# A change to a kernel

A Trainium2 kernel in raw Bass. Each change is traced through the code before it is run; then its result is given, and at the end why.

## The inputs

From the reference program:

~~~python
D_MODEL = 1024
BATCH = 1
SEQ = 512
DEPTH = 1
RET_HEADS = 4
RET_DK = 64
RET_DV = 128
RET_CHUNK = 128
DSA_HEADS = 8
DSA_KV_HEADS = 2
DSA_HD = 64
IDX_HEADS = 8
IDX_HD = 64
TOPK_MAX = 256
Q_BLOCK = 128
N_EXPERTS = 32
TOP_K = 4
D_EXPERT = D_MODEL
SWIGLU_LIMIT = 7.0
SWIGLU_ALPHA = 1.702
MOE_BLOCK = 128
EPS = 1e-6
RET_W = RET_HEADS * RET_DV
DSA_W = DSA_HEADS * DSA_HD
MIX_W = RET_W + DSA_W
IN_SPLITS = (RET_HEADS * RET_DK,
             RET_HEADS * RET_DK,
             RET_W,
             RET_W,
             DSA_HEADS * DSA_HD,
             DSA_KV_HEADS * DSA_HD,
             DSA_KV_HEADS * DSA_HD,
             IDX_HEADS * IDX_HD,
             IDX_HD,
             IDX_HEADS)
IN_COLS = sum(IN_SPLITS)
kernel_name = 'hybrid_retention_dsa_moe_layer'
_drawn_inputs = setup_inputs
def setup_inputs(seed: int = 0) -> dict:
    key = jax.random.key(seed)
    ks = jax.random.split(key, 16)
    f32 = jnp.float32
    def nrm(k, shape, scale):
        return jax.random.normal(k, shape, f32) * scale
    return {
        'x': nrm(ks[0], (BATCH, SEQ, D_MODEL), 1.0),
        'c': nrm(ks[1], (BATCH, D_MODEL), 1.0),
        'ada_w': nrm(ks[2], (DEPTH, D_MODEL, 6 * D_MODEL), 0.5 * D_MODEL ** -0.5),
        'ada_b': nrm(ks[3], (DEPTH, 6 * D_MODEL), 0.02),
        'norm1_g': 1.0 + nrm(ks[4], (DEPTH, D_MODEL), 0.02),
        'w_in': nrm(ks[5], (DEPTH, D_MODEL, IN_COLS), D_MODEL ** -0.5),
        'mix_scale': 1.0 + nrm(ks[6], (DEPTH, MIX_W), 0.02),
        'w_o': nrm(ks[7], (DEPTH, MIX_W, D_MODEL), MIX_W ** -0.5),
        'norm2_g': 1.0 + nrm(ks[8], (DEPTH, D_MODEL), 0.02),
        'router_w': nrm(ks[9], (DEPTH, D_MODEL, N_EXPERTS), D_MODEL ** -0.5),
        'router_b': nrm(ks[10], (DEPTH, N_EXPERTS), 0.01),
        'w_gu': nrm(ks[11], (DEPTH, N_EXPERTS, D_MODEL, 2 * D_EXPERT), D_MODEL ** -0.5),
        'b_gu': nrm(ks[12], (DEPTH, N_EXPERTS, 2 * D_EXPERT), 0.01),
        'w_down': nrm(ks[13], (DEPTH, N_EXPERTS, D_EXPERT, D_MODEL), D_EXPERT ** -0.5),
        'b_down': nrm(ks[14], (DEPTH, N_EXPERTS, D_MODEL), 0.01),
        'final_g': 1.0 + nrm(ks[15], (D_MODEL,), 0.02),
    }
def setup_inputs(seed=0):
    import zlib
    import numpy as np
    out = dict(_drawn_inputs(seed))
    spreads = {}
    factors = {'norm1_g': 3.105,
     'mix_scale': 6.937,
     'norm2_g': 11.527,
     'router_b': 21.462,
     'b_gu': 43.538,
     'b_down': 180.167,
     'final_g': 22.802}
    for name, (base, spread) in spreads.items():
        noise = np.random.default_rng([zlib.crc32(name.encode()), seed]).standard_normal(out[name].shape)
        drawn = base * np.exp(spread * noise) if base else spread * noise
        out[name] = __import__('jax').numpy.asarray(drawn.astype(out[name].dtype))
    for name, factor in factors.items():
        out[name] = (out[name] * factor).astype(out[name].dtype)
    return out
~~~

## The kernel

This version passes the check below. Parts that the changes do not touch are left out, as marked.

~~~python
import math
from contextlib import ExitStack
import numpy as np
import concourse.bass as bass
from concourse import mybir
ALU = mybir.AluOpType
ACT = mybir.ActivationFunctionType
AX = mybir.AxisListType
F32 = mybir.dt.float32
F32R = mybir.dt.float32r
BF16 = mybir.dt.bfloat16
I32 = mybir.dt.int32
U32 = mybir.dt.uint32
P = 128
D = 1024
S = 512
T = S // P
KD = D // P
EPS = 1e-6
RH, RDV = 4, 128
AH, AG, HD = 8, 2, 64
IH = 8
N_SEL = min(256, S // 4)
E = 32
K = 4
FE = 1024
LIMIT, ALPHA = 7.0, 1.702
CAP = P
BLOCKS = S // CAP
OVER = (S * K) // (CAP + 1)
ITEMS = E + OVER
MASKED, TAKEN = -1.0e38, -3.0e38
UNSEEN = -1.0e30
LOG_G = [math.log1p(-2.0 ** (-5 - h)) for h in range(RH)]
# ... lines 35 to 46 stand in the diff
A_HT = A_VEC + 1
A_IK = A_HT + KD
# ... lines 49 to 57 left out
A_RK = A_RQ + 2
A_RV = A_RK + 2
# ... lines 60 to 66 left out
D_WO = D_QK + T * AH
AFTER_MIX = [f"o{t}{q}" for t in range(T - 1) for q in range(2)] + ["l0", "o30", "c0", "l1", "o31"]
AFTER_MIX += ["c1", "l2", "l3", "c2", "c3"]
D_ = {name: D_WO + n for n, name in enumerate(AFTER_MIX)}
# ... lines 71 to 75 left out
def build(nc, x, c, ada_w, ada_b, norm1_g, w_in, mix_scale, w_o, norm2_g, router_w, router_b,
# ... lines 77 to 80 left out
    w_gu, b_gu, w_down, b_down = w_gu[0], b_gu[0], w_down[0], b_down[0]
# ... lines 82 to 84 left out
    ctx = ExitStack()
    with ctx:
        def sb(name, shape, dt=F32):
# ... lines 88 to 98 stand in the diff
            v = area[:, at:at + n]
            if len(dims) == 2:
                v = v.rearrange("p (a b) -> p a b", a=dims[0])
            if len(dims) == 3:
                v = v.rearrange("p (a b c) -> p a b c", a=dims[0], b=dims[1])
            return v
# ... lines 105 to 120 left out
        RS_AT = [sum(RS_W[:m]) for m in range(T)]
# ... lines 122 to 135 left out
        xn2 = view(0, T, D)
        rw = view(4096, KD, E)
        lgt = view(4352, T, E)
# ... lines 139 to 153 stand in the diff
        b_part = view(14336, 3 * D // 2).bitcast(BF16)[0:96, :]
        ident = sb("ident", [P, P])
# ... lines 156 to 159 left out
        after = dist[:, P:2 * P]
# ... lines 161 to 171 left out
        modB = sb("modB", [P, 16])
        a1 = sb("a1", [P, KD])
        a2 = sb("a2", [P, KD])
        ss = sb("ss", [P, 16])
# ... lines 176 to 178 left out
        nmax = sb("nmax", [P, 4])
# ... lines 180 to 188 left out
        blk = sb("blk", [P, T * K])
        flag = sb("flag", [P, 1])
        pos = sb("pos", [P, 1])
# ... lines 192 to 206 stand in the diff
        x_hi = sb("x_hi", [P, KD, P], F32R)
        x_lo = sb("x_lo", [P, KD, P], F32R)
        g_vals, g_bias = ring[0:1, 4 * SLOT:5 * SLOT], ring[0:1, 5 * SLOT:6 * SLOT]
# ... lines 210 to 216 left out
        dst_i, tok_i = routes[:, 1632:1680].bitcast(I32), routes[:, 1680:1728].bitcast(I32)
        consts_ready, late_consts = sem("consts_ready"), sem("late_consts")
# ... lines 219 to 228 stand in the diff
        w_hi_ready, w_lo_ready, rg_half = sem("w_hi_ready"), sem("w_lo_ready"), sem("rg_half")
        wo_used = sem("wo_used")
        act_full, act_taken = sem("act_full"), sem("act_taken")
        dve_full, dve_taken = sem("dve_full"), sem("dve_taken")
# ... lines 233 to 241 left out
        g_bias_in, g_stored = sem("g_bias_in"), sem("g_stored")
# ... lines 243 to 247 left out
        x2_ready, xn2_ready, xn2_stored = sem("x2_ready"), sem("xn2_ready"), sem("xn2_stored")
# ... lines 249 to 252 left out
        lists_ready = sem("lists_ready")
# ... lines 254 to 264 stand in the diff
        diag_ready, sum_full, sum_taken = sem("diag_ready"), sem("sum_full"), sem("sum_taken")
        x3_ready, last_root, out_ready, out_done = (sem("x3_ready"), sem("last_root"),
                                                    sem("out_ready"), sem("out_done"))
        def slot(n):
            s = n % SLOTS
            return ring[:, s * SLOT:(s + 1) * SLOT]
        def wcols(n, width=256):
            return slot(n)[:, 0:KD * width].rearrange("p (k n) -> p k n", k=KD)
        def w_half(h):
            if h < 2:
                return wcols(LOAD_W[0], 136)[:, :, 128 * h:128 + 8 * h]
            return wcols(LOAD_W[h // 2])[:, :, (h % 2) * P:(h % 2 + 1) * P]
# ... lines 277 to 287 stand in the diff
        def half_done(h):
# ... lines 289 to 295 left out
        def abank(j):
            return bank[j % 3]
        def hbank(k):
# ... lines 299 to 308 stand in the diff
        def half_cols(n):
            return slice((n % 2) * 512, (n % 2) * 512 + 512)
        block = ctx.enter_context(nc.Block())
        @block.sync
        def _(sp):
            sp.dma_start(cs[:], c.rearrange("o (p k) -> p (o k)", p=P)).then_inc(small_in, 16)
            sp.dma_start(vec_in[0:48, :], ada_b.rearrange("o (j p) -> (o j) p", p=P)).then_inc(small_in, 16)
            sp.dma_start(vec_in[48:56, :], norm1_g.rearrange("o (j p) -> (o j) p", p=P)).then_inc(small_in, 16)
            sp.dma_start(vec_in[56:64, :], norm2_g.rearrange("o (j p) -> (o j) p", p=P)).then_inc(small_in, 16)
# ... lines 318 to 325 left out
            WIN_COLS = [None, 2304, 2560, 2048, None, None, 0, 256, 1024, 1280, 512, 768]
# ... lines 327 to 335 left out
            def w_in_load(i, n):
# ... lines 337 to 352 left out
                else:
                    at = WIN_COLS[i]
                    load(n, wcols(n), win[:, :, at:at + 256])
            for n, which in enumerate(SEQUENCE):
# ... lines 357 to 363 left out
                elif which == "B":
                    k, half = divmod(LOAD_B.index(n), 2)
                    load(n, slot(n), ada[:, k, 2048 * (half + 1):2048 * (half + 2)])
# ... lines 367 to 426 stand in the diff
                sp.dma_start(rows_of(t)[:, :, cols], y_dram[t * P * K:(t + 1) * P * K, cols]
                             .rearrange("(p k) d -> p k d", k=K)).then_inc(y_in[n], 16)
            for n in range(2 * T):
                t, cols = n // 2, half_cols(n)
                sp.wait_ge(out_ready, n + 1)
                sp.dma_start(out[t * P:(t + 1) * P, cols], xs[:, t, cols]).then_inc(out_done, 16)
            sp.wait_ge(out_done, 16 * 2 * T)
        @block.gpsimd
        def _(pool):
# ... lines 436 to 497 left out
            for t in range(T):
                pool.wait_ge(xn2_ready, t + 1)
                pool.dma_start(xn2_dram[t * P:(t + 1) * P, :], xn2[:, t, :]).then_inc(xn2_stored, 16)
            pool.wait_ge(xn2_stored, 16 * T)
            pool.wait_ge(lists_ready, 1)
            last_token, last_row = pool.to_reg(S - 1), pool.to_reg(S * K - 1)
            def gather():
# ... lines 505 to 540 stand in the diff
            steps = [0]
# ... lines 542 to 545 left out
            def copy(dst, src, scale=1.0):
                return nc.scalar.activation(dst, src, ACT.Copy, scale=scale)
            def affine(dst, src, scale, bias):
                return nc.scalar.activation(dst, src, ACT.Identity, scale=scale, bias=bias)
            a.wait_ge(small_in, 16 * 5)
            nc.scalar.activation(csig[:], cs[:], ACT.Sigmoid).then_inc(csig_ready, 1)
            for t in range(T):
# ... lines 553 to 558 stand in the diff
                copy(xn[:, t, :], xs[:, t, :], ri[:, t:t + 1]).then_inc(xn_ready, 1)
            j = A_VEC
            a.wait_ge(act_full, j + 1)
            copy(vecT[:], abank(j)[:, 0:72]).then_inc(act_taken, 1)
            def rest_scale(low, high):
                for n in B_POOL:
                    k, r = n // 2, LOAD_B[n]
                    if low < r < high:
                        a.wait_ge(landed[r % SLOTS], 16 * (r // SLOTS + 1))
# ... lines 568 to 689 left out
            def h2(t):
                for half in range(2):
                    j = A_H2 + 2 * t + half
                    a.wait_ge(act_full, j + 1)
                    for q in range(4):
                        k = 4 * half + q
                        last = affine(hT[:, k, t * P:(t + 1) * P], abank(j)[:, q * P:(q + 1) * P], a2[:, k:k + 1],
                                      modB[:, k:k + 1])
                    last.then_inc(act_taken, 1)
# ... lines 699 to 702 left out
            normal(2)
# ... lines 704 to 763 stand in the diff
                nc.scalar.activation(rt[:, t:t + 1], ss[:, t:t + 1], ACT.Sqrt, scale=1.0 / D,
                                     bias=epsc[:]).then_inc(last_root, 1)
        @block.tensor
        def _(pe):
# ... lines 768 to 1006 left out
            pe.transpose(bank[1][:, 0:P], tabT, ident[:]).then_inc(table_full, 1)
            pe.wait_ge(table_in, 2)
            pe.matmul(bank[2][:, 0:1], after, flag[:], start=True, stop=True).then_inc(table_full, 1)
            pe.wait_ge(table_in, 3)
            pe.matmul(bank[4][:, 0:16], tab, sel16[:], start=True, stop=True)
# ... lines 1012 to 1080 stand in the diff
                pe.wait_ge(y_in[n], 16)
                if n >= 4:
# ... lines 1083 to 1088 left out
        def _(v):
# ... lines 1090 to 1129 left out
            for k in range(KD):
# ... lines 1131 to 1137 left out
                tt(h_lo[:, k, :], h_whole[k], h_hi[:, k, :].bitcast(F32), ALU.subtract).then_inc(h_lo_ready, 1)
            for h in range(2, 10):
                w_lo_part(h)
            for n in range(3 * IH):
                t, h = 1 + n // IH, n % IH
                w = (t + 1) * P
                o = score[:, SC_AT[t]:SC_AT[t] + w]
                v.wait_ge(act_taken, A_SC + n + 1)
# ... lines 1146 to 1160 stand in the diff
                for r in range(N_SEL // 8):
# ... lines 1162 to 1315 left out
            lists(0, E).then_inc(lists_ready, 1)
            v.wait_ge(table_full, 1)
            done(nc.vector.tensor_copy(tab, bank[1][:, 0:P]))
# ... lines 1319 to 1379 stand in the diff
            last.then_inc(diag_ready, 1)
# ... lines 1381 to 1388 left out
            for n in range(2 * T):
                t, cols = n // 2, half_cols(n)
# ... lines 1391 to 1418 left out
~~~

## The check

Each version is built for the chip and then run in the instruction-level simulator with its race detector on. The run must end, and the outputs must be finite and agree with the reference within bounds. A version can fail by a data race, a semaphore race, a deadlock, NaN or inf, wrong values, a read of memory that it has not written, or a refusal by the build. The simulator fills memory that was never written with NaN and refuses most reads of bytes that still belong to an earlier tile.

## Change 1, to the kernel above

~~~diff
--- before.py
+++ after.py
@@ -35,12 +35,13 @@
 SLOPE = [2.0 ** (-8.0 * (h + 1) / AH) for h in range(AH)]
 W_IDX = (HD ** -0.5) * (IH ** -0.5)
 SLOT = 2048
-SLOTS, E_SLOTS = 6, 8
+SLOTS = 6
 SEQUENCE = "A" * 8 + "WWWBBBWBWBBW" + "BWBBW" * 2 + "BBWBWB" + "OOOO"
 LOAD_A, LOAD_W, LOAD_B, LOAD_O = [[n for n, m in enumerate(SEQUENCE) if m == which] for which in "AWBO"]
 assert [n % SLOTS for n in LOAD_O] == [0, 1, 2, 3]
 GU, DN = 8, 4
-HALVES = 2 * GU
+CHUNKS = GU + DN
+PARTS = 4
 HALF = SLOT // 2
 AHEAD = 4
 A_VEC = 0
@@ -88,11 +89,13 @@
             return ctx.enter_context(nc.sbuf_tensor(name, shape, dt))
         def sem(name):
             return ctx.enter_context(nc.semaphore(name))
-        bank = [ctx.enter_context(nc.psum_tensor(f"bank{i}", [P, 512], F32)) for i in range(8)]
+        banks = ctx.enter_context(nc.psum_tensor("bank", [P, 4096], F32))
+        bank = [banks[:, 512 * i:512 * i + 512] for i in range(8)]
         ring = sb("ring", [P, SLOTS * SLOT])
         xs = sb("xs", [P, T, D])
         AREA = 18440
         area = sb("area", [P, AREA])
+        area_at = nc.sbuf_base - 4 * AREA
         def view(at, *dims):
             n = int(np.prod(dims))
             assert at + n <= AREA, (at, dims)
@@ -139,15 +142,13 @@
         isq = view(4608, 2 * K, P)
         isl = view(5632, 2 * K, P)
         xg = view(16384, D)
-        xgT = view(1024, KD, P)
-        gc = view(2048, 2, 512)
-        uc = view(3072, 2, 512)
-        gu_ = view(4096, 2, 512)
-        sg = view(5120, 2, 512)
-        act = view(6144, D)
-        actT = view(7168, KD, P)
-        ys = view(8192, D)
-        diag = view(2048, T * (K - 1), P)
+        xgT = view(4608, KD, P)
+        gc = view(7680, D)
+        uc = view(11264, D)
+        ys = view(12288, D)
+        sg = view(13312, D)
+        act = view(17408, D)
+        diag = view(11264, T * (K - 1), P)
         g2_row = view(9216, D)
         fg_row = view(10240, D)
         b_raw = view(11264, 3 * D)
@@ -192,15 +193,21 @@
         sel16 = sb("sel16", [P, 16])
         hot96 = sb("hot96", [96, 48], BF16)
         over_i = sb("over_i", [1, 17], I32)
-        sel = sb("sel", [96, P], BF16)
+        sel_g, sel_d = sb("sel_g", [96, P], BF16), sb("sel_d", [96, P], BF16)
         gidx = sb("gidx", [P, 1], U32)
         sidx = sb("sidx", [P, 1], U32)
-        w_hi = sb("w_hi", [P, AHEAD, HALF], F32R)
-        w_lo = sb("w_lo", [P, AHEAD, HALF], F32R)
+        with ExitStack() as projecting:
+            w_hi = projecting.enter_context(nc.sbuf_tensor("w_hi", [P, AHEAD, HALF], F32R))
+            w_lo = projecting.enter_context(nc.sbuf_tensor("w_lo", [P, AHEAD, HALF], F32R))
+        e_hi = sb("e_hi", [P, PARTS, SLOT], F32R)
+        e_lo_at = [nc.sbuf_base, nc.sbuf_base + 4 * SLOT, area_at, area_at + 4 * SLOT]
+        e_lo = [nc.alloc_sbuf_tensor_at(f"e_lo{n}", [P, SLOT], F32R, offset=at) for n, at in enumerate(e_lo_at)]
+        act_hi = nc.alloc_sbuf_tensor_at("act_hi", [P, KD, P], F32R, offset=area_at + 4 * 5632)
+        act_lo = nc.alloc_sbuf_tensor_at("act_lo", [P, KD, P], F32R, offset=area_at + 4 * 6656)
         with ExitStack() as first:
             h_lo = first.enter_context(nc.sbuf_tensor("h_lo", [P, KD, S], F32R))
             h_hi = first.enter_context(nc.sbuf_tensor("h_hi", [P, KD, S], F32R))
-        ring_more = sb("ring_more", [P, (E_SLOTS - SLOTS) * SLOT])
+        ring_more = sb("ring_more", [P, 2 * SLOT])
         with ExitStack() as second:
             hT = second.enter_context(nc.sbuf_tensor("hT", [P, KD, S], F32))
             ro = hT[:, 0:4, :].rearrange("p t (h e) -> p t h e", h=RH)
@@ -219,10 +226,8 @@
         small_in, key_in, query_in = sem("small_in"), sem("key_in"), [sem("query_in0"), sem("query_in1")]
         x_in = [sem(f"x_in{t}") for t in range(T)]
         landed = [sem(f"landed{i}") for i in range(SLOTS)]
-        gu_in = [sem(f"gu_in{i}") for i in range(4)]
-        down_in = [sem(f"down_in{i}") for i in range(DN)]
-        hi_ready, lo_ready, half_used = sem("hi_ready"), sem("lo_ready"), sem("half_used")
-        down_used = sem("down_used")
+        raw_in = [sem(f"raw_in{i}") for i in range(SLOTS)]
+        hi_ready, lo_ready, chunk_used = sem("hi_ready"), sem("lo_ready"), sem("chunk_used")
         xhi_ready, xlo_ready = sem("xhi_ready"), sem("xlo_ready")
         ada_used = sem("ada_used")
         rest_scaled, rest_used = sem("rest_scaled"), [sem("rest_used_even"), sem("rest_used_odd")]
@@ -254,11 +259,14 @@
         gate_diff, gate_exp = sem("gate_diff"), sem("gate_exp")
         tables_ready, bias_in, bias_ready = sem("tables_ready"), sem("bias_in"), sem("bias_ready")
         gidx_ready, gathered = sem("gidx_ready"), sem("gathered")
-        sidx_ready, scattered, sel_ready = sem("sidx_ready"), sem("scattered"), sem("sel_ready")
-        turn_full, turn_taken = sem("turn_full"), sem("turn_taken")
+        sidx_ready, scattered = sem("sidx_ready"), sem("scattered")
+        sel_g_ready, sel_d_ready = sem("sel_g_ready"), sem("sel_d_ready")
+        g_bias_used, d_bias_used = sem("g_bias_used"), sem("d_bias_used")
+        xt_full, xt_taken, at_full = sem("xt_full"), sem("xt_taken"), sem("at_full")
+        ahi_ready, alo_ready = sem("ahi_ready"), sem("alo_ready")
         banks_free, gate_ready, sig_ready, act_ready = (sem("banks_free"), sem("gate_ready"),
                                                         sem("sig_ready"), sem("act_ready"))
-        prod_ready, y_ready = sem("prod_ready"), sem("y_ready")
+        prod_ready, y_ready, down_free = sem("prod_ready"), sem("y_ready"), sem("down_free")
         all_scattered = sem("all_scattered")
         last_rows_in = sem("last_rows_in")
         y_in = [sem(f"y_in{n}") for n in range(2 * T)]
@@ -277,11 +285,8 @@
         def split_half(parts, h):
             width = 8 if h == 1 else P
             return parts[:, h % AHEAD, 0:KD * width].rearrange("p (k n) -> p k n", k=KD)
-        def raw(w):
-            return ring[:, (w % 4) * SLOT:(w % 4 + 1) * SLOT]
-        def down_raw(q):
-            at = (4 + q) * SLOT
-            return ring[:, at:at + SLOT] if q < 2 else ring_more[:, at - SLOTS * SLOT:at - SLOTS * SLOT + SLOT]
+        def raw(s):
+            return ring[:, s * SLOT:(s + 1) * SLOT]
         QUERY = [A_AQ] + [A_VT + 1 + m for m in range(3)]
         HALF_PRODUCT = [A_IK, A_IW] + [A_IQ + m for m in range(4)] + [A_AK, A_AV] + QUERY
         HALF_PRODUCT += [A_RQ, A_RQ + 1, A_RK, A_RK + 1]
@@ -299,10 +304,26 @@
             return bank[1 + k % 7]
         def dbank(j):
             return bank[3] if j == D_RG + T - 1 else bank[4 + j % 3]
-        def wcols(n, width=256):
-            return slot(n)[:, 0:KD * width].rearrange("p (k n) -> p k n", k=KD)
-        def raw(w):
-            return slot(w % 4)
+        class Opening:
+            def __init__(self, i):
+                self.i, self.n0 = i, CHUNKS * i
+            def at(self, c):
+                return self.n0 + c
+            def raw_slot(self, c):
+                return (c + 4) % SLOTS
+            def landed(self, c):
+                s = self.raw_slot(c)
+                return raw_in[s], 16 * ((self.n0 + c + 4) // SLOTS + (1 if s >= 4 else 0))
+        class Later:
+            def __init__(self, i):
+                self.i = i
+            def at(self, c):
+                return self.i * CHUNKS + (c - DN)
+            def raw_slot(self, c):
+                return c % SLOTS
+            def landed(self, c):
+                s = c % SLOTS
+                return raw_in[s], self.i * 32 + 16 * (c // SLOTS + (1 if s >= 4 else 0))
         def rows_of(t):
             rows = ring[:, t * K * D:(t + 1) * K * D] if t < T - 1 else ring_more[:]
             return rows.rearrange("p (k d) -> p k d", k=K)
@@ -367,60 +388,55 @@
                 else:
                     i = LOAD_O.index(n)
                     load(n, slot(n).rearrange("p (k n) -> p k n", k=2), wo[:, 2 * i:2 * i + 2, :])
-            def gu_chunk(w, e):
-                half, k4, g = w // 4, (w // 2) % 2, w % 2
-                src = w_gu[e, 4 * k4 * P:(4 * k4 + 4) * P, g * FE + half * 512:g * FE + half * 512 + 512]
-                sp.dma_start(raw(w).rearrange("p (k n) -> p k n", k=4),
-                             src.rearrange("(k p) n -> p k n", p=P)).then_inc(gu_in[w % 4], 16)
-            def down_chunk(q, e):
-                src = w_down[e, 2 * q * P:(2 * q + 2) * P, :].rearrange("(k p) n -> p k n", p=P)
-                sp.dma_start(down_raw(q).rearrange("p (k n) -> p k n", k=2), src).then_inc(down_in[q], 16)
-            sp.wait_ge(g_stored, 16)
-            down_chunk(0, 0)
-            down_chunk(1, 0)
-            sp.wait_ge(act_full, A_RV + 2 * T)
-            down_chunk(2, 0)
-            down_chunk(3, 0)
-            for w in range(4):
-                if w < 3:
-                    sp.wait_ge(wo_used, w + 1)
-                else:
-                    sp.wait_ge(dve_full, D_["o31"] + 1)
-                gu_chunk(w, 0)
-            def gu_later(w, i, e):
-                sp.wait_ge(lo_ready, i * HALVES + (2 * (w - 4) + 2))
-                gu_chunk(w % GU, e)
-            def down_later(q, i, e):
-                sp.wait_ge(down_used, i * DN + (q + 1 - DN))
-                down_chunk(q, e)
-            def item(i, e, e_next, ahead):
-                gu_later(4, i, e)
-                gu_later(5, i, e)
+            def gu_chunk(period, c, e):
+                s = period.raw_slot(c)
+                sp.dma_start(raw(s), w_gu[e, c * P:(c + 1) * P, :]).then_inc(raw_in[s], 16)
+            def down_chunk(period, c, q, e):
+                s = period.raw_slot(c)
+                src = w_down[e, 2 * q * P:(2 * q + 2) * P, :].rearrange("(p k) n -> p k n", k=2)
+                sp.dma_start(raw(s).rearrange("p (k n) -> p k n", k=2), src).then_inc(raw_in[s], 16)
+            def raw_free(period, c):
+                sp.wait_ge(lo_ready, period.at(c) - (SLOTS - 1))
+            def opening(i, e):
+                period = Opening(i)
+                for c in range(GU):
+                    if i > 0 or c >= SLOTS:
+                        raw_free(period, c)
+                    elif c == 0:
+                        sp.wait_ge(g_stored, 16)
+                    elif 2 <= c < 5:
+                        sp.wait_ge(wo_used, c - 1)
+                    elif c == 5:
+                        sp.wait_ge(dve_full, D_["o31"] + 1)
+                    gu_chunk(period, c, e)
+            def steady(i, e, e_before):
+                period = Later(i)
+                for c in range(GU):
+                    raw_free(period, c)
+                    gu_chunk(period, c, e)
                 for q in range(DN):
-                    down_later(q, i, e)
-                gu_later(6, i, e)
-                gu_later(7, i, e)
-                for w in range(ahead):
-                    gu_later(w + GU, i, e_next)
-            for w in range(4, GU):
-                gu_later(w, 0, 0)
-            for w in range(4):
-                gu_later(w + GU, 0, 1)
-            with sp.Fori(1, E - 1) as i:
-                item(i, i, i + 1, 4)
+                    raw_free(period, GU + q)
+                    down_chunk(period, GU + q, q, e_before)
+            def closing(i, e_before):
+                period = Later(i)
+                for q in range(DN):
+                    raw_free(period, q)
+                    down_chunk(period, q, q, e_before)
+            opening(0, 0)
+            with sp.Fori(1, E) as i:
+                steady(i, i, i - 1)
+            closing(E, E - 1)
             sp.wait_ge(tables_ready, 1)
             n_over = sp.value_load(over_i[0:1, 16:17], min_val=0, max_val=OVER)
-            e32 = sp.value_load(over_i[0:1, 0:1], min_val=0, max_val=E - 1)
-            item(E - 1, E - 1, e32, 2)
             with sp.If(n_over > 0):
-                for w in range(2, 4):
-                    gu_later(w + GU, E - 1, e32)
-                with sp.Fori(E, ITEMS) as i:
+                e_first = sp.value_load(over_i[0:1, 0:1], min_val=0, max_val=E - 1)
+                opening(E, e_first)
+                with sp.Fori(E + 1, ITEMS) as i:
                     e = sp.value_load(over_i[0:1, bass.ds(i - E, 1)], min_val=0, max_val=E - 1)
-                    e_next = sp.value_load(over_i[0:1, bass.ds(i - (E - 1), 1)], min_val=0, max_val=E - 1)
-                    item(i, e, e_next, 4)
-                for w in range(2, 4):
-                    sp.wait_ge(gu_in[w], 16 * (2 * ITEMS + 1))
+                    e_before = sp.value_load(over_i[0:1, bass.ds(i - (E + 1), 1)], min_val=0, max_val=E - 1)
+                    steady(i, e, e_before)
+                e_last = sp.value_load(over_i[0:1, OVER - 1:OVER], min_val=0, max_val=E - 1)
+                closing(ITEMS, e_last)
             sp.wait_ge(all_scattered, 1)
             for n in range(2 * T):
                 t, cols = n // 2, half_cols(n)
@@ -505,36 +521,53 @@
                 pool.indirect_dma_start(out=xg, out_offset=None, in_=xn2_dram,
                                         in_offset=bass.IndirectOffsetOnAxis(ap=gidx[:, 0:1], axis=0),
                                         bounds_check=last_token, oob_is_err=False).then_inc(gathered, 16)
+            def choose_bias(sel, at, ready):
+                pool.tensor_copy(sel[:], hot96[:, at].broadcast_to((96, P))).then_inc(ready, 1)
             pool.tensor_copy(gidx[:].bitcast(I32), tok_i[:, 0:1]).then_inc(gidx_ready, 1)
             pool.wait_ge(gidx_ready, 1)
             gather()
             pool.sem_clear(gidx_ready)
-            pool.tensor_copy(sel[:], hot96[:, 0:1].broadcast_to((96, P))).then_inc(sel_ready, 1)
-            def item(i):
-                nxt = pool.snap(i + 1)
-                pool.wait_ge(turn_full, i * 4 + 2)
+            choose_bias(sel_g, slice(0, 1), sel_g_ready)
+            choose_bias(sel_d, slice(0, 1), sel_d_ready)
+            def bring(i, nxt):
+                pool.wait_ge(xt_full, i * 2 + 2)
                 pool.wait_ge(gathered, i * 16 + 16)
-                pool.tensor_copy(gidx[:].bitcast(I32), tok_i[:, bass.ds(nxt, 1)]).then_inc(gidx_ready, 1)
+                pool.tensor_copy(gidx[:].bitcast(I32), tok_i[:, nxt]).then_inc(gidx_ready, 1)
                 pool.wait_ge(gidx_ready, 1)
                 gather()
                 pool.sem_clear(gidx_ready)
-                pool.wait_ge(down_used, i * DN + 1)
-                pool.tensor_copy(sel[:], hot96[:, bass.ds(nxt, 1)].broadcast_to((96, P))).then_inc(sel_ready, 1)
-                pool.wait_ge(y_ready, i + 1)
-                pool.tensor_copy(sidx[:].bitcast(I32), dst_i[:, bass.ds(i, 1)]).then_inc(sidx_ready, 1)
+                pool.wait_ge(g_bias_used, i + 1)
+                choose_bias(sel_g, nxt, sel_g_ready)
+            def store(i, before, now):
+                pool.wait_ge(d_bias_used, i)
+                choose_bias(sel_d, now, sel_d_ready)
+                pool.wait_ge(y_ready, i)
+                pool.tensor_copy(sidx[:].bitcast(I32), dst_i[:, before]).then_inc(sidx_ready, 1)
                 pool.wait_ge(sidx_ready, 1)
                 pool.indirect_dma_start(out=y_dram,
                                         out_offset=bass.IndirectOffsetOnAxis(ap=sidx[:, 0:1], axis=0),
                                         in_=ys, in_offset=None,
                                         bounds_check=last_row, oob_is_err=False).then_inc(scattered, 16)
                 pool.sem_clear(sidx_ready)
-                pool.wait_ge(scattered, i * 16 + 16)
-            with pool.Fori(0, E) as i:
-                item(i)
+                pool.wait_ge(scattered, i * 16)
+            def opening(i):
+                bring(i, slice(i + 1, i + 2))
+            def steady(i):
+                nxt, before, now = pool.snap(i + 1), pool.snap(i - 1), pool.snap(i + 0)
+                bring(i, bass.ds(nxt, 1))
+                store(i, bass.ds(before, 1), bass.ds(now, 1))
+            def closing(i):
+                store(i, slice(i - 1, i), slice(i, i + 1))
+            opening(0)
+            with pool.Fori(1, E) as i:
+                steady(i)
+            closing(E)
             n_over = pool.value_load(over_i[0:1, 16:17], min_val=0, max_val=OVER)
             with pool.If(n_over > 0):
-                with pool.Fori(E, ITEMS) as i:
-                    item(i)
+                opening(E)
+                with pool.Fori(E + 1, ITEMS) as i:
+                    steady(i)
+                closing(ITEMS)
             nc.gpsimd.memset(sidx[:], 0).then_inc(all_scattered, 1)
         @block.scalar
         def _(a):
@@ -553,6 +586,7 @@
                 a.wait_ge(x_in[t], 16)
                 done(nc.scalar.activation(xn[:, t, :], xs[:, t, :], ACT.Square, accum_out=ss[:, t:t + 1]))
             a.wait_ge(consts_ready, 1)
+            copy(nmax[:, 0:1], ident[:, 0:1]).then_inc(down_free, 1)
             nc.scalar.activation(rt[:, 0:T], ss[:, 0:T], ACT.Sqrt, scale=1.0 / D, bias=epsc[:]).then_inc(rms_root, 1)
             a.wait_ge(rms_inv, 1)
             for t in range(T):
@@ -704,60 +738,82 @@
             h2(2)
             normal(3)
             h2(3)
-            def turn(u, dst, bank_no, scales=None):
-                a.wait_ge(turn_full, u + 1)
-                if scales is None:
-                    copy(dst, bank[bank_no][:].rearrange("p (k n) -> p k n", k=4)).then_inc(turn_taken, 1)
-                    return
-                for q in range(4):
-                    k = scales + q
-                    last = affine(dst[:, q, :], bank[bank_no][:, q * P:(q + 1) * P], a2[:, k:k + 1],
-                                  modB[:, k:k + 1])
-                last.then_inc(turn_taken, 1)
-            def hi(i, h):
-                w = h % HALVES // 2
-                if h % 2 == 0:
-                    a.wait_ge(gu_in[w % 4], i * 32 + (16 * (h // 8) + 16))
-                if h >= AHEAD:
-                    a.wait_ge(half_used, i * HALVES + (h + 1 - AHEAD))
-                copy(w_hi[:, h % AHEAD, :], raw(w)[:, (h % 2) * HALF:(h % 2 + 1) * HALF]).then_inc(hi_ready, 1)
-            def x_turn(u, n, bank_no, half):
-                turn(u, xgT[:, 4 * half:4 * half + 4, :], bank_no, 4 * half)
-                a.wait_ge(turn_taken, u + 1)
-                copy(x_hi[:, 4 * half:4 * half + 4, :], xgT[:, 4 * half:4 * half + 4, :]).then_inc(xhi_ready, 1)
-            def item(i):
-                def sigmoid(p):
-                    a.wait_ge(gate_ready, i * 2 + (p + 1))
-                    nc.scalar.activation(sg[:, p, :], gc[:, p, :], ACT.Sigmoid, scale=ALPHA).then_inc(sig_ready, 1)
-                for h in range(AHEAD, 12):
-                    hi(i, h)
-                sigmoid(0)
-                for h in range(12, HALVES + 3):
-                    hi(i, h)
-                turn(i * 4 + 2, actT[:, 0:4, :], 6)
-                sigmoid(1)
-                hi(i, HALVES + 3)
-                x_turn(i * 4 + 3, i * 2 + 2, 7, 0)
-                turn(i * 4 + 4, actT[:, 4:8, :], 6)
-                x_turn(i * 4 + 5, i * 2 + 3, 7, 1)
-                a.wait_ge(down_used, i * DN + DN)
-                a.wait_ge(sel_ready, i + 2)
-                copy(ys[:, 0:512], bank[4][:])
-                copy(ys[:, 512:1024], bank[5][:]).then_inc(y_ready, 1)
+            def hi(period, c):
+                a.wait_ge(*period.landed(c))
+                if period.i is not first or c >= PARTS:
+                    a.wait_ge(chunk_used, period.at(c) - (PARTS - 1))
+                copy(e_hi[:, c % PARTS, :], raw(period.raw_slot(c))).then_inc(hi_ready, 1)
+            def x_parts(i):
+                for half in range(2):
+                    a.wait_ge(xt_full, i * 2 + (half + 1))
+                    for q in range(4):
+                        k = 4 * half + q
+                        last = affine(xgT[:, k, :], bank[6 + half][:, q * P:(q + 1) * P], a2[:, k:k + 1],
+                                      modB[:, k:k + 1])
+                    last.then_inc(xt_taken, 1)
+                    a.wait_ge(xt_taken, i * 2 + (half + 1))
+                    copy(x_hi[:, 4 * half:4 * half + 4, :], xgT[:, 4 * half:4 * half + 4, :]).then_inc(xhi_ready, 1)
+            def act_parts(i):
+                for half in range(2):
+                    a.wait_ge(at_full, i * 2 + (half - 1))
+                    copy(act_hi[:, 4 * half:4 * half + 4, :],
+                         bank[6 + half].rearrange("p (k n) -> p k n", k=4)).then_inc(ahi_ready, 1)
+            def sigmoid(i):
+                a.wait_ge(gate_ready, i + 1)
+                nc.scalar.activation(sg, gc, ACT.Sigmoid, scale=ALPHA).then_inc(sig_ready, 1)
+            def rows_out():
+                copy(ys, banks[:, 2048:3072]).then_inc(y_ready, 1)
+            first = 0
+            def opening(i):
+                period, after = Opening(i), Later(i + 1)
+                for c in range(PARTS, GU):
+                    hi(period, c)
+                sigmoid(i)
+                x_parts(i + 1)
+                for c in range(PARTS):
+                    hi(after, c)
+            def steady(i):
+                period, after = Later(i), Later(i + 1)
+                act_parts(i)
+                for c in range(PARTS, CHUNKS):
+                    hi(period, c)
+                sigmoid(i)
+                x_parts(i + 1)
+                for c in range(3):
+                    hi(after, c)
+                a.wait_ge(chunk_used, i * CHUNKS + 8)
+                a.wait_ge(sel_g_ready, i + 2)
+                rows_out()
+                a.wait_ge(y_ready, i)
+                copy(ss[:, 0:1], ss[:, 1:2]).then_inc(down_free, 1)
+                hi(after, 3)
+            def closing(i):
+                act_parts(i)
+                a.wait_ge(chunk_used, i * CHUNKS)
+                a.wait_ge(scattered, (i - 1) * 16)
+                rows_out()
+                a.wait_ge(y_ready, i)
+                copy(ss[:, 0:1], ss[:, 1:2]).then_inc(down_free, 1)
             a.wait_ge(*half_done(W_HALVES - 1))
-            for h in range(AHEAD):
-                hi(0, h)
-            x_turn(0, 0, 6, 0)
-            x_turn(1, 1, 7, 1)
+            for c in range(PARTS):
+                hi(Opening(0), c)
+            x_parts(0)
             a.wait_ge(gate_diff, 1)
             nc.scalar.activation(gates[:], dgate[:], ACT.Exp).then_inc(gate_exp, 1)
             a.wait_ge(tables_ready, 1)
-            with a.Fori(0, E) as i:
-                item(i)
+            opening(0)
+            with a.Fori(1, E) as i:
+                steady(i)
+            closing(E)
+            first = None
             n_over = a.value_load(over_i[0:1, 16:17], min_val=0, max_val=OVER)
             with a.If(n_over > 0):
-                with a.Fori(E, ITEMS) as i:
-                    item(i)
+                for c in range(PARTS):
+                    hi(Opening(E), c)
+                opening(E)
+                with a.Fori(E + 1, ITEMS) as i:
+                    steady(i)
+                closing(ITEMS)
             for t in range(T):
                 a.wait_ge(x3_ready, 2 * t + 2)
                 done(nc.scalar.activation(rows_of(t)[:, 1, :], xs[:, t, :], ACT.Square, accum_out=ss[:, t:t + 1]))
@@ -1012,69 +1068,98 @@
             pe.matmul(bank[5][0:96, 0:16], q_mod, sel16[:], start=True, stop=True)
             pe.matmul(bank[4][0:1, 32:48], eid[:], sel16[:], start=True, stop=True)
             pe.matmul(bank[4][0:1, 48:49], ones[:, 0:1], flag[:], start=True, stop=True).then_inc(table_full, 1)
-            def turn(u, bank_no, src):
+            def x_turn(i, half):
                 for q in range(4):
-                    mm = pe.transpose(bank[bank_no][:, q * P:(q + 1) * P], src[:, q * P:(q + 1) * P], ident[:])
-                mm.then_inc(turn_full, 1)
-            def item(i):
-                pe.wait_ge(sel_ready, i + 1)
+                    k = 4 * half + q
+                    mm = pe.transpose(bank[6 + half][:, q * P:(q + 1) * P], xg[:, k * P:(k + 1) * P], ident[:])
+                mm.then_inc(xt_full, 1)
+            def act_turn(i, half):
+                pairs = act.rearrange("p (q f k) -> p q k f", q=DN, k=2)
+                pe.wait_ge(xt_taken, i * 2 + (half + 1))
+                for q in range(4):
+                    mm = pe.transpose(bank[6 + half][:, q * P:(q + 1) * P], pairs[:, 2 * half + q // 2, q % 2, :],
+                                      ident[:])
+                mm.then_inc(at_full, 1)
+            def gate_up(period):
+                i = period.i
+                pe.wait_ge(sel_g_ready, i + 1)
                 pe.wait_ge(xlo_ready, i * 2 + 2)
-                for p in range(2):
-                    pe.wait_ge(banks_free, i * 2 + (p + 1))
-                    gb, ub = bank[2 * p], bank[2 * p + 1]
-                    pe.matmul(gb[:], sel[:], b_part[:, p * 512:p * 512 + 512], start=True, stop=False)
-                    pe.matmul(ub[:], sel[:], b_part[:, 1024 + p * 512:1536 + p * 512], start=True, stop=False)
-                    for h in range(8 * p, 8 * p + 8):
-                        w = h // 2
-                        pe.wait_ge(lo_ready, i * HALVES + (h + 1))
-                        for k in range(2):
-                            kk = 4 * ((w // 2) % 2) + 2 * (h % 2) + k
-                            o = (gb, ub)[w % 2][:]
-                            hi = w_hi[:, h % AHEAD, k * 512:(k + 1) * 512]
-                            lo = w_lo[:, h % AHEAD, k * 512:(k + 1) * 512]
-                            pe.matmul(o, x_hi[:, kk, :], hi, start=False, stop=False)
-                            pe.matmul(o, x_hi[:, kk, :], lo, start=False, stop=False)
-                            mm = pe.matmul(o, x_lo[:, kk, :], hi, start=False, stop=(kk == KD - 1))
-                        mm.then_inc(half_used, 1)
-                pe.wait_ge(act_ready, i * 2 + 1)
-                pe.wait_ge(turn_taken, i * 4 + 1)
-                turn(i * 4 + 2, 6, act[:, 0:512])
+                if i is not 0:
+                    pe.wait_ge(banks_free, i)
+                for b in range(4):
+                    mm = pe.matmul(bank[b][:], sel_g[:], b_part[:, b * 512:b * 512 + 512], start=True, stop=False)
+                mm.then_inc(g_bias_used, 1)
+                for c in range(GU):
+                    pe.wait_ge(lo_ready, period.at(c) + 1)
+                    for b in range(4):
+                        cols = slice(b * 512, b * 512 + 512)
+                        hi, lo = e_hi[:, c % PARTS, cols], e_lo[c % PARTS][:, cols]
+                        pe.matmul(bank[b][:], x_hi[:, c, :], hi, start=False, stop=False)
+                        pe.matmul(bank[b][:], x_hi[:, c, :], lo, start=False, stop=False)
+                        mm = pe.matmul(bank[b][:], x_lo[:, c, :], hi, start=False, stop=(c == GU - 1))
+                    mm.then_inc(chunk_used, 1)
+            def down(period, c0):
+                i = period.i
+                pe.wait_ge(sel_d_ready, i)
+                pe.wait_ge(down_free, i)
+                for q in range(2):
+                    mm = pe.matmul(bank[4 + q][:], sel_d[:], b_part[:, 2048 + q * 512:2560 + q * 512], start=True,
+                                   stop=False)
+                mm.then_inc(d_bias_used, 1)
+                pe.wait_ge(alo_ready, i * 2)
+                for n in range(DN):
+                    c = c0 + n
+                    pe.wait_ge(lo_ready, period.at(c) + 1)
+                    for k in range(2):
+                        kk = 2 * n + k
+                        for q in range(2):
+                            cols = slice(k * D + q * 512, k * D + q * 512 + 512)
+                            hi, lo = e_hi[:, c % PARTS, cols], e_lo[c % PARTS][:, cols]
+                            pe.matmul(bank[4 + q][:], act_hi[:, kk, :], hi, start=False, stop=False)
+                            pe.matmul(bank[4 + q][:], act_hi[:, kk, :], lo, start=False, stop=False)
+                            mm = pe.matmul(bank[4 + q][:], act_lo[:, kk, :], hi, start=False, stop=(kk == KD - 1))
+                    mm.then_inc(chunk_used, 1)
+            def opening(i):
+                gate_up(Opening(i))
                 pe.wait_ge(gathered, i * 16 + 32)
-                pe.wait_ge(turn_taken, i * 4 + 2)
-                turn(i * 4 + 3, 7, xg[:, 0:512])
                 for half in range(2):
-                    pe.wait_ge(turn_taken, i * 4 + 3 + 2 * half)
-                    if half == 0:
-                        for q in range(2):
-                            pe.matmul(bank[4 + q][:], sel[:], b_part[:, 2048 + q * 512:2560 + q * 512], start=True,
-                                      stop=False)
-                    for c4 in range(2):
-                        wq = 2 * half + c4
-                        pe.wait_ge(down_in[wq], i * 16 + 16)
-                        w = down_raw(wq).rearrange("p (k n) -> p k n", k=2)
-                        for k in range(2):
-                            kk = 4 * half + 2 * c4 + k
-                            for q in range(2):
-                                mm = pe.matmul(bank[4 + q][:], actT[:, kk, :], w[:, k, q * 512:(q + 1) * 512],
-                                               start=False, stop=(kk == KD - 1))
-                        mm.then_inc(down_used, 1)
-                    if half == 0:
-                        pe.wait_ge(act_ready, i * 2 + 2)
-                        turn(i * 4 + 4, 6, act[:, 512:1024])
-                        pe.wait_ge(turn_taken, i * 4 + 4)
-                        turn(i * 4 + 5, 7, xg[:, 512:1024])
+                    if i == 0:
+                        pe.wait_ge(xt_taken, half + 1)
+                    else:
+                        pe.wait_ge(alo_ready, i * 2 + (half - 1))
+                    x_turn(i + 1, half)
+            def steady(i):
+                period = Later(i)
+                pe.wait_ge(act_ready, i)
+                act_turn(i, 0)
+                act_turn(i, 1)
+                gate_up(period)
+                pe.wait_ge(gathered, i * 16 + 32)
+                for half in range(2):
+                    pe.wait_ge(alo_ready, i * 2 + (half - 1))
+                    x_turn(i + 1, half)
+                down(period, GU)
+            def closing(i):
+                pe.wait_ge(act_ready, i)
+                act_turn(i, 0)
+                act_turn(i, 1)
+                down(Later(i), 0)
             pe.wait_ge(gathered, 16)
             pe.wait_ge(table_in, 1)
-            turn(0, 6, xg[:, 0:512])
-            turn(1, 7, xg[:, 512:1024])
+            x_turn(0, 0)
+            x_turn(0, 1)
             pe.wait_ge(bias_ready, 1)
             pe.wait_ge(tables_ready, 1)
-            with pe.Fori(0, E) as i:
-                item(i)
+            opening(0)
+            with pe.Fori(1, E) as i:
+                steady(i)
+            closing(E)
             n_over = pe.value_load(over_i[0:1, 16:17], min_val=0, max_val=OVER)
             with pe.If(n_over > 0):
-                with pe.Fori(E, ITEMS) as i:
-                    item(i)
+                opening(E)
+                with pe.Fori(E + 1, ITEMS) as i:
+                    steady(i)
+                closing(ITEMS)
             pe.wait_ge(diag_ready, 1)
             for n in range(2 * T):
                 t = n // 2
@@ -1146,15 +1231,21 @@
                 stt(out=o, in0=rel[:, n % 3, 0:w], scalar=iw[:, t, h:h + 1],
                     in1=future[:, S - w:S] if h == 0 else o, op0=ALU.mult, op1=ALU.add).then_inc(rel_added, 1)
                 v.wait_ge(rel_added, n + 1)
-            def lo(i, h):
-                v.wait_ge(hi_ready, i * HALVES + (h + 1))
-                w = h % HALVES // 2
-                tt(w_lo[:, h % AHEAD, :], raw(w)[:, (h % 2) * HALF:(h % 2 + 1) * HALF],
-                   w_hi[:, h % AHEAD, :].bitcast(F32), ALU.subtract).then_inc(lo_ready, 1)
-            def x_rest(n, half):
-                v.wait_ge(xhi_ready, n + 1)
-                at = slice(4 * half, 4 * half + 4)
-                tt(x_lo[:, at, :], xgT[:, at, :], x_hi[:, at, :].bitcast(F32), ALU.subtract).then_inc(xlo_ready, 1)
+            def lo(period, c):
+                v.wait_ge(hi_ready, period.at(c) + 1)
+                tt(e_lo[c % PARTS][:], raw(period.raw_slot(c)), e_hi[:, c % PARTS, :].bitcast(F32),
+                   ALU.subtract).then_inc(lo_ready, 1)
+            def x_rest(i):
+                for half in range(2):
+                    v.wait_ge(xhi_ready, i * 2 + (half + 1))
+                    at = slice(4 * half, 4 * half + 4)
+                    tt(x_lo[:, at, :], xgT[:, at, :], x_hi[:, at, :].bitcast(F32), ALU.subtract).then_inc(xlo_ready, 1)
+            def act_rest(i):
+                for half in range(2):
+                    v.wait_ge(ahi_ready, i * 2 + (half - 1))
+                    at = slice(4 * half, 4 * half + 4)
+                    tt(act_lo[:, at, :], bank[6 + half].rearrange("p (k n) -> p k n", k=4),
+                       act_hi[:, at, :].bitcast(F32), ALU.subtract).then_inc(alo_ready, 1)
             for t in range(1, T):
                 w = (t + 1) * P
                 o = score[:, SC_AT[t]:SC_AT[t] + w]
@@ -1319,61 +1410,69 @@
             done(nc.vector.tensor_reduce(pos[:], tab, AX.X, ALU.max))
             done(ts(flag[:], pos[:], 0.0, None, ALU.is_gt))
             nc.vector.memset(flag[0:E, :], 0.0).then_inc(table_in, 1)
-            lo(0, 0)
+            lo(Opening(0), 0)
             v.wait_ge(table_full, 2)
             done(nc.vector.tensor_copy(pos[:], bank[2][:, 0:1]))
             ts(sel16[:], iota_p[:, 0:16], pos[:, 0:1], flag[:, 0:1], ALU.is_equal, ALU.mult).then_inc(table_in, 1)
             tt(dgate[:], top8[:, :, 0:K], top8[:, :, 0:1].broadcast_to((P, T, K)), ALU.subtract).then_inc(gate_diff, 1)
-            lo(0, 1)
+            lo(Opening(0), 1)
             v.wait_ge(table_full, 3)
             done(nc.vector.tensor_copy(dstf[:, E:48], bank[4][:, 0:16]))
             done(nc.vector.tensor_copy(hot96[:, E:48], bank[5][0:96, 0:16]))
             done(nc.vector.tensor_copy(over_i[:], bank[4][0:1, 32:49]))
-            for scratch in (pos, blk):
-                nc.vector.memset(scratch[:], 0.0).then_inc(banks_free, 1)
             lists(E, 48).then_inc(tables_ready, 1)
-            lo(0, 2)
-            lo(0, 3)
-            for half in range(2):
-                x_rest(half, half)
+            v.wait_ge(xn2_stored, 16 * T)
+            lo(Opening(0), 2)
+            lo(Opening(0), 3)
+            x_rest(0)
             v.wait_ge(gate_exp, 1)
             done(nc.vector.tensor_reduce(ss[:, 0:T], gates[:], AX.X, ALU.add))
             done(nc.vector.reciprocal(ri[:, 0:T], ss[:, 0:T]))
             done(tt(gates[:], gates[:], ri[:, 0:T].unsqueeze(2).broadcast_to((P, T, K)), ALU.mult))
-            def item(i):
-                def clip_gate(p):
-                    v.wait_ge(half_used, i * HALVES + 8 * (p + 1))
-                    ts(gc[:, p, :], bank[2 * p][:], LIMIT, None, ALU.min).then_inc(gate_ready, 1)
-                    ts(uc[:, p, :], bank[2 * p + 1][:], LIMIT, -LIMIT, ALU.min, ALU.max).then_inc(banks_free, 1)
-                def product(p):
-                    v.wait_ge(banks_free, i * 2 + (p + 3))
-                    stt(out=gu_[:, p, :], in0=uc[:, p, :], scalar=1.0, in1=gc[:, p, :], op0=ALU.add,
-                        op1=ALU.mult).then_inc(prod_ready, 1)
-                def activation(p):
-                    v.wait_ge(prod_ready, i * 2 + (p + 1))
-                    v.wait_ge(sig_ready, i * 2 + (p + 1))
-                    tt(act[:, p * 512:(p + 1) * 512], gu_[:, p, :], sg[:, p, :], ALU.mult).then_inc(act_ready, 1)
-                for h in range(AHEAD, 11):
-                    lo(i, h)
-                clip_gate(0)
-                lo(i, 11)
-                product(0)
-                lo(i, 12)
-                activation(0)
-                for h in range(13, HALVES + 3):
-                    lo(i, h)
-                clip_gate(1)
-                product(1)
-                lo(i, HALVES + 3)
-                activation(1)
-                for half in range(2):
-                    x_rest(i * 2 + 2 + half, half)
-            with v.Fori(0, E) as i:
-                item(i)
+            def clip(i, full):
+                v.wait_ge(chunk_used, full)
+                ts(gc, banks[:, 0:1024], LIMIT, None, ALU.min).then_inc(gate_ready, 1)
+                ts(uc, banks[:, 1024:2048], LIMIT, -LIMIT, ALU.min, ALU.max).then_inc(banks_free, 1)
+            def swiglu(i):
+                v.wait_ge(banks_free, i + 1)
+                stt(out=uc, in0=uc, scalar=1.0, in1=gc, op0=ALU.add, op1=ALU.mult).then_inc(prod_ready, 1)
+                v.wait_ge(prod_ready, i + 1)
+                v.wait_ge(sig_ready, i + 1)
+                tt(act, uc, sg, ALU.mult).then_inc(act_ready, 1)
+            def opening(i):
+                period, after = Opening(i), Later(i + 1)
+                for c in range(PARTS, GU):
+                    lo(period, c)
+                clip(i, period.at(GU))
+                swiglu(i)
+                x_rest(i + 1)
+                for c in range(PARTS):
+                    lo(after, c)
+            def steady(i):
+                period, after = Later(i), Later(i + 1)
+                lo(period, 4)
+                lo(period, 5)
+                act_rest(i)
+                for c in range(6, CHUNKS - 1):
+                    lo(period, c)
+                clip(i, period.at(GU))
+                lo(period, CHUNKS - 1)
+                swiglu(i)
+                x_rest(i + 1)
+                for c in range(PARTS):
+                    lo(after, c)
+            opening(0)
+            with v.Fori(1, E) as i:
+                steady(i)
+            act_rest(E)
             n_over = v.value_load(over_i[0:1, 16:17], min_val=0, max_val=OVER)
             with v.If(n_over > 0):
-                with v.Fori(E, ITEMS) as i:
-                    item(i)
+                for c in range(PARTS):
+                    lo(Opening(E), c)
+                opening(E)
+                with v.Fori(E + 1, ITEMS) as i:
+                    steady(i)
+                act_rest(ITEMS)
             for t in range(T):
                 for k in range(K - 1):
                     last = ts(diag[:, t * (K - 1) + k, :], ident[:], gates[:, t, k:k + 1], None, ALU.mult)
~~~

### Trace

1. Hunks in order.
   - Constants: `SLOTS=6`, `CHUNKS=12`, `PARTS=4`.
   - PSUM becomes one tensor with `bank[i]` as slices; `area_at` is recorded.
   - Area views move: `xgT`, `gc`, `uc`, `ys`, `sg`, `act`, `diag`.
   - `sel` splits in two; `w_hi`/`w_lo` are released and `e_hi`, `e_lo`, `act_hi`, `act_lo` placed.
   - Semaphores: `raw_in`, `chunk_used`, `down_free`, `at_full`, `ahi_ready`, `alo_ready` and others.
   - Classes `Opening` and `Later` give chunk numbers and slots.
   - SP, Pool, ACT and PE bodies become opening, steady and closing; the DVE body becomes opening, steady and a last `act_rest`. The DVE tail, which writes `diag`, is context.

2. Placement outside the area. `w_hi` and `w_lo` held 2 x 4 x 1024 x 4 = 32768 bytes; `e_hi` holds 4 x 2048 x 4 = 32768 in their place. `h_lo` therefore keeps its start. `e_lo[0]` and `e_lo[1]` cover the next 16384 bytes, which are also `h_lo` and later `ring_more`. The first `lo` waits for `hi_ready`, and the first `hi` follows `a.wait_ge(*half_done(W_HALVES - 1))`, so the projections are done. `ring_more` is loaded only after `all_scattered`.

3. Area words, one by one.
   - `e_lo[2]`, `e_lo[3]`: 0 to 4096, over `xn2`; `v.wait_ge(xn2_stored, 16 * T)` precedes `lo(Opening(0), 2)`.
   - `xgT`: 4608 to 5632, over `isq`. The last reader of `isq` is in left-out lines.
   - `act_hi`: 5632 to 6656; `act_lo`: 6656 to 7680; `gc`: 7680 to 8704.
   - `uc`: 11264 to 12288; `ys`: 12288 to 13312; `sg`: 13312 to 14336; `b_part`: 14336 to 15872; `xg`: 16384 to 17408; `act`: 17408 to 18432, below 18440.
   - `diag`: T * (K - 1) * P = 12 x 128 = 1536 words, so 11264 to 12800. The last 512 words lie inside `ys`. This is taken up in step 9.

4. Chunk numbers. Opening(0) gives 0 to 7. Later(1).at(0) = 12 - 4 = 8, and c = 11 gives 19; Later(2) starts at 20. Closing, Later(32), gives 380 to 383; Opening(32) starts at 384 and Later(33) at 392. There is no gap.
   Landing counts: slot 4 at c = 0 expects 16 * (4//6 + 1) = 16, and at c = 6 expects 32. Slot 0 at c = 2 expects 16, Later(1) c = 0 expects 32, c = 6 expects 48. Closing slot 0 expects 1024, with 1 + 62 + 1 = 64 loads made. Opening(32) slot 4 expects 16 * 65, with 2 + 62 before it. All agree, and each slot reload waits for the prior subtraction through `raw_free`.

5. Could ACT and PE lock up? In steady(1), `hi(after, 0..2)` wait for `chunk_used` 17, 18, 19. The wait for `rows_out` is 20, the end of down. PE reaches that from chunks 4 to 11 of the same period, all split beforehand, so it can proceed. `down_free` is 1 from the early copy; steady(1) makes it 2; steady(31) makes it 32, which closing(32) requires; closing makes it 33 for steady(33). `banks_free` before Opening(32) is 32, as asked. `sel_d_ready` counts 2 after the initial choice and store(1), and down(i) asks for i. No cycle appears.

6. Does `act_hi` change under down? `act_parts(i)` waits for `at_full`, raised by transposes that PE issues after the previous down. The TensorE page says matmuls complete in program order, so those reads are over. `x_hi` is protected likewise by `xt_full` after `gate_up`. Banks 6 and 7: `x_turn` waits `alo_ready`, and `act_turn` waits `xt_taken`. ACT and DVE touch bank 6 one after the other through `ahi_ready`.

7. Bias and layout. `b_part` columns 0 to 2047 match banks 0 to 3, gate then up. The down rows `(p k)` give row 256q + 2p + k, and `pairs` takes feature 256q + 2f + k. The product matches. `act` is rewritten only in `swiglu`, after `clip` has waited for PE to pass its transposes.

8. `ys` during the loop: steady `rows_out` waits `sel_g_ready` at i + 2, which Pool raises in bring(i), after store(i - 1) ended with `pool.wait_ge(scattered, i * 16)` for that i. Closing uses `a.wait_ge(scattered, (i - 1) * 16)`. ACT's overwrites of `ys` are ordered against the scatters.

9. Now the `diag` write. Without overflow items DVE runs `act_rest(E)`, whose last wait is `v.wait_ge(ahi_ready, ...)` at 2 * 32 + 0 = 64. It then loads `n_over`, skips the If and goes straight to `last = ts(diag[:, t * (K - 1) + k, :], ident[:], ...)`. With overflow items the same follows `act_rest(ITEMS)`. The hunk is contiguous there, so no left-out wait stands between.
   Blocks 8 to 11 (t = 2, k = 2, and t = 3) start at 11264 + 8 * 128 = 12288, the first word of `ys`. On ACT, closing waits for `chunk_used` and writes `copy(ys, banks[:, 2048:3072])`. PE can finish that down only after `alo_ready` from this very `act_rest`.
   Is DVE ordered after that copy or its scatter? It would need a wait such as one for `y_ready` or `all_scattered`; it waits for neither. Is ACT ordered after `diag`? It waits for `chunk_used`, `scattered` and `y_ready`; `diag_ready` is not among them. Two engines write the same 512 words with nothing between them, and the scatter DMA reads those words as well.

10. Was this overlap there before? The old `diag` covered 2048 to 3584, over `gc` and `uc`, DVE's own buffers, with `ys` at 8192. The hazard comes from the new addresses. In likely timing DVE finishes the twelve small writes while PE is still doing the four down chunks, so `ys` would then also replace `diag` blocks 8 to 11. That value error is a consequence of the same overlap.

11. Weighing. Semaphore counts, slots and space close. `isq` under `xgT` rests on unseen lines. The `diag` write against the last `ys` copy is unordered on every schedule, with or without overflow items, and the race detector should report it before outputs are compared. Wrong values would rank second. The forecast is a data race between DVE's `diag` and ACT's `ys` or its scatter.

Verdict before the run: it fails with a data race (chance of passing: 4 in 100).

### Result

The version failed with a data race.

~~~text
RaceCondition: Single-core race (core 0)
WRITE(area) without proper synchronization with prior op READ(area) that updates scattered to 496, but this WRITE only waited on scattered >= 480. The prior op is SDMA packets on SWDGE queue 0 (qPoolDynamic) engines 0,1,2,3,4,5,6,7,8,9,10,11,12,13,14,15 (#81 on engine 0).
Prior Instruction I-735 :  PL DMACopy wait:S[sidx_ready]>=1 out=[dt.float32@expert_rows_set:[[1024, 2048], [1, 1024]]] in=[dt.float32@area_set+12288:[[18440, 128], [1, 1024]], dt.uint32@sidx_set:[[1, 128], [1, 1]], R[Pool_val_2047_673]] queue=qPoolDynamic mode=Copy oob_is_err=False cce_op=AluOpType.bypass single_packet=False ant_dge_precooked=False  update:S[scattered]+=16
Current Instruction I-5509 : DVE TensorScalarPtr out=[dt.float32@area_set+12288:[[18440, 128], [1, 128]]] in=[dt.float32@ident_set:[[128, 128], [1, 128]], dt.float32@gates_set+10:[[16, 128], [1, 1]]] op0=AluOpType.mult reverse0=False op1=AluOpType.bypass reverse1=False apply_transpose=False is_tensor_scalar_addr=False is_scalar_tensor_tensor=False is_tensor_tensor_scan=False negate_second_output=False 
~~~

## Trying a fix

Step 9 found this: I-5509, the DVE `diag` write at word 12288, has only scattered >= 480 behind it, while scatter I-735 reads `ys` until 496. A repair needs 1536 words unused by ACT, PE and DMA then; 7680 to 9216 supplies them without another wait.

~~~diff
--- before.py
+++ after.py
@@ -149,5 +149,5 @@
         sg = view(13312, D)
         act = view(17408, D)
-        diag = view(11264, T * (K - 1), P)
+        diag = view(7680, T * (K - 1), P)
         g2_row = view(9216, D)
         fg_row = view(10240, D)
~~~

`diag` then covers `gc`, whose last sigmoid read DVE has awaited through `sig_ready`, and 8704 to 9216, a gap left by the old `ys`. It ends exactly where `g2_row` starts and clears `act_lo`. The old loop buffers filled this range, so a left-out loop tenant is unlikely; a left-out tail user, or a fault hidden behind this race such as the `ss` copies beside the last squares, remains possible. A pass is likelier. Chance of passing: 77 in 100.

The patched version failed with a data race.

~~~text
RaceCondition: Single-core race (core 0)
WRITE(ss) without proper synchronization with prior op WRITE(ss) which is Activation instruction #1127, but this WRITE is only synchronized with Activation instructions through #1126.
Prior Instruction I-1593 : ACT Activation wait:S[y_ready]>=32 out=[dt.float32@ss_set:[[16, 128], [1, 1]]] in=[dt.float32@ss_set+1:[[16, 128], [1, 1]], 0, 1, 0] func=ActivationFunctionType.Copy  update:S[down_free]++1
Current Instruction I-1787 : ACT Activation wait:S[x3_ready]>=2 out=[dt.float32@ring_set+1024:[[12288, 128], [1, 1024]], dt.float32@ss_set:[[16, 128], [1, 1]]] in=[dt.float32@xs_set:[[4096, 128], [1, 1024]], 0, 1, 0] func=ActivationFunctionType.Square  update:S[act_step]++1
~~~

### A second try, on top of the first

The `diag` race is gone; another fault that it hid shows. I-1593 is the `down_free` copy of `closing`, whose y_ready wait is 32; it writes column 0 of `ss`. I-1787, the t = 0 Square, writes that column through `accum_out`. Both are on ACT, but I-1787 is synchronized only through #1126, one short of the copy's #1127. The new copy uses `ss` as a dummy. In the loop PE's `down_free` wait and `chunk_used` order successive copies; after the last `closing` nothing does. ACT must wait for that copy. The count is one early copy plus one per `steady` and `closing`: 33 after closing(32), 48 after closing(47), so i + 1. `closing` serves both paths; the common tail knows no fixed count.

~~~diff
--- before.py
+++ after.py
@@ -795,4 +795,5 @@
                 a.wait_ge(y_ready, i)
                 copy(ss[:, 0:1], ss[:, 1:2]).then_inc(down_free, 1)
+                a.wait_ge(down_free, i + 1)
             a.wait_ge(*half_done(W_HALVES - 1))
             for c in range(PARTS):
~~~

The wait makes ACT see its own copy complete before any Square, which also covers the copy's read of column 1. `opening` raises no `down_free`, so 33 and 48 are reached exactly and no deadlock arises; later increments follow the wait on ACT. The remaining risk is a further fault in the tail, partly left out, or in output values not yet compared. The run has already passed the loop, so a pass is likelier. Chance of passing: 80 in 100.

The patched version passed the check.

The pass confirms both patched lines together, not on a chip. Both cure: `diag` shares no words with `ys`, and ACT awaits its last `ss` copy. A dummy destination that the tail leaves alone would mend the second fault as well. I-1593, with y_ready at 32, points to a run without overflow items, so the count 48 was most likely not exercised.

## Why change 1 failed

The rule comes from the first message: a write must be ordered after an earlier read of the same bytes. The 480 most likely reached DVE through ACT: `rows_out` in `steady(31)` waits for `sel_g_ready` 33, which Pool raises in `bring(31)`, after `store(30)` waited for that count. Before the change the two views lay apart, so no wait was needed.

The second message applies the same demand to two writes of the same bytes on ACT: the later needs a wait or an explicit drain that covers the earlier. Before the change no dummy copy into `ss` stood in front of the squares.

A chip could be harmed by the `diag` overlap (not run): the DMA page gives only the completion semaphore as ordering. Where DVE writes first, the later `ys` copy replaces blocks 8 to 11 before PE, held by `y_in`, reads them. That the `ss` fault would harm a chip is not shown: ACT issues the copy before the squares, and their `x3_ready`, raised in left-out lines, most likely follows the last scatter; the added wait supplies the order that the message asks for.

The trace in hindsight. The forecast was right, and by the real cause; steps 3 and 9 decided it and hold. Step 9 argued from closing's copy and "its scatter"; the message names the scatter before it, with closing's due to reach 512. The hazard is the same, one item earlier.

The trace missed the second fault. Step 5 counted `down_free` rightly, as what PE needs, but did not ask what orders the last dummy copy before the squares that write `ss` again. Step 2 is wrong that `h_lo` keeps its start: `sel` became `sel_g` and `sel_d` in front of it, which moves it by 256 bytes a partition; neither fault turns on that.

Step 3's `isq` under `xgT` rested on left-out lines; the patched version keeps that placement, and the simulator raised no objection there. The wrong values of step 10 stay not run.

To carry over. When a change moves scratch views within one area, compute the full span of each view, the ones used only after the loop included, and check for every overlap that the neighbour's reads and writes, by an engine or a DMA, are ordered before or after the view's writes, following the waits of whichever comes later. Give a dummy instruction's destination the same check: its last write needs an order before the next use, on its own engine too if that is ACT, DVE or Pool.
